# A change to a kernel

A Trainium2 kernel in raw Bass. Each change is traced through the code before it is run; then its result is given, and at the end why.

## The inputs

From the reference program:

~~~python
D_MODEL = 1024
BATCH = 1
SEQ = 256
DEPTH = 1
DEC_BATCH = 1
DEC_SEQ = 512
PAST_LEN = 128
RET_HEADS = 8
RET_DK = 64
RET_DV = 64
RET_WIDTH = RET_HEADS * RET_DV
RET_CHUNK = 128
ROPE_BASE = 10000.0
HG_HEADS = 4
HG_DK = 128
HG_DV = 128
HG_KDIM = HG_HEADS * HG_DK
HG_WIDTH = HG_HEADS * HG_DV
HG_CHUNK = 64
HG_SUB = 8
D_FF = 2816
CONV_W = 3
EPS = 1e-6
IN_SPLITS = (RET_HEADS * RET_DK, RET_HEADS * RET_DK, RET_WIDTH, RET_WIDTH,
             HG_KDIM, HG_KDIM, HG_KDIM, HG_WIDTH, HG_WIDTH, D_MODEL, D_MODEL)
D_IN = 2 * RET_HEADS * RET_DK + 2 * RET_WIDTH + 3 * HG_KDIM + 2 * HG_WIDTH + 2 * D_MODEL
F32 = jnp.float32
kernel_name = "hybrid_retention_hgrn2_convffn_encoder"
_drawn_inputs = setup_inputs
def setup_inputs(seed: int = 0) -> dict:
    key = jax.random.key(seed)
    ks = jax.random.split(key, 16)
    def dense(k, shape, fan_in):
        return jax.random.normal(k, shape, F32) * fan_in ** -0.5
    def gain(k, shape):
        return 1.0 + 0.02 * jax.random.normal(k, shape, F32)
    return {
        "x_prompt": jax.random.normal(ks[0], (BATCH, SEQ, D_MODEL), F32),
        "x_sample": jax.random.normal(ks[1], (DEC_BATCH, DEC_SEQ, D_MODEL), F32),
        "w_in": dense(ks[2], (DEPTH, D_MODEL, D_IN), D_MODEL),
        "lower_bounds": 0.1 * jax.random.normal(ks[3], (DEPTH + 1, 2, HG_KDIM), F32),
        "w_ret_norm": gain(ks[4], (DEPTH, RET_WIDTH)),
        "w_hg_norm": gain(ks[5], (DEPTH, HG_WIDTH)),
        "w_ret_up": dense(ks[6], (DEPTH, RET_WIDTH, D_MODEL), RET_WIDTH),
        "w_hg_up": dense(ks[7], (DEPTH, HG_WIDTH, D_MODEL), HG_WIDTH),
        "w_out": dense(ks[8], (DEPTH, D_MODEL, D_MODEL), D_MODEL),
        "norm_mix": gain(ks[9], (DEPTH, D_MODEL)),
        "norm_ffn": gain(ks[10], (DEPTH, D_MODEL)),
        "w_ffn_in": dense(ks[11], (DEPTH, D_MODEL, 2 * D_FF), D_MODEL),
        "conv_w": dense(ks[12], (DEPTH, CONV_W, D_FF), CONV_W),
        "conv_b": 0.01 * jax.random.normal(ks[13], (DEPTH, D_FF), F32),
        "w_ffn_down": dense(ks[14], (DEPTH, D_FF, D_MODEL), D_FF),
        "norm_final": gain(ks[15], (D_MODEL,)),
    }
def setup_inputs(seed=0):
    import zlib
    import numpy as np
    out = dict(_drawn_inputs(seed))
    spreads = {}
    factors = {'lower_bounds': 8.0,
     'w_ret_norm': 28.754,
     'w_hg_norm': 27.09,
     'norm_mix': 3.305,
     'norm_ffn': 14.338,
     'conv_b': 39.736,
     'norm_final': 8.191}
    for name, (base, spread) in spreads.items():
        noise = np.random.default_rng([zlib.crc32(name.encode()), seed]).standard_normal(out[name].shape)
        drawn = base * np.exp(spread * noise) if base else spread * noise
        out[name] = jnp.asarray(drawn.astype(out[name].dtype))
    for name, factor in factors.items():
        out[name] = (out[name] * factor).astype(out[name].dtype)
    return out
~~~

## The kernel

This version passes the check below. Parts that the changes do not touch are left out, as marked.

~~~python
from contextlib import ExitStack
import numpy as np
import concourse.bass as bass
from concourse import mybir
ALU = mybir.AluOpType
ACT = mybir.ActivationFunctionType
F32 = mybir.dt.float32
F32R = mybir.dt.float32r
U32 = mybir.dt.uint32
P = 128
D = 1024
KD = D // P
NS, NP = 512, 256
T = NS + NP
NT = T // P
# ... lines 16 to 19 left out
FF = 2816
NF = FF // P
EPS = 1e-6
STRIP = NS + 3 * P
UNIT = 1024
HALF = T // 2
HK = KD // 2
PIECE = UNIT // 2
# ... lines 28 to 31 left out
U_O0 = U_UP + 3 * KD
U_O1 = U_O0 + 4
U_D = U_O1 + 4
UNITS = U_D + NF
A11, A12, S2, S1, S3, A22, S4 = range(7)
def taken(lo, hi):
    out = []
    for i in range(lo, hi):
        behind = i > lo
        if i == 0:
            out += [(0, A11), (0, A12), (1, A11), (1, A12), (0, S2), (0, S1), (0, S3)]
            continue
        if i == 1:
            out += [(0, A22), (0, S4), (1, S2), (1, S1), (1, S3)]
            continue
        out += [(i, A11)] + [(i - 1, A22)] * behind + [(i, A12)] + [(i - 1, S4)] * behind + [(i, S2), (i, S1), (i, S3)]
    return out + [(hi - 1, A22), (hi - 1, S4)]
ORD, PLACE, UPLACE, FREED, PIECES = {}, {}, {}, {}, {}
# ... lines 50 to 52 left out
for _lo, _hi in CHUNKS:
    for _f in taken(_lo, _hi):
        ORD[_f], PLACE[_f], PIECES[_p], FREED[_p] = len(ORD), _p, _f, (True, len(ORD) + 1)
        _p += 1
    for _n in range(U_D + _lo, U_D + _hi):
        UPLACE[_n] = _p
        PIECES[_p], PIECES[_p + 1] = None, _n
        FREED[_p] = FREED[_p + 1] = (False, _n + 1)
        _p += 2
PLACES = _p
BASE = 2 * U_D
def raw_of(i):
# ... lines 65 to 76 stand in the diff
LEVELS = [1 << i for i in range(9)]
JOBS = ["hoT", "roT", "diag", 1, 2, 4, "hgT", 8, 16, 32, 64, 128, 256, "hgPV", "rvT"]
MERGED = ["roT", "diag", 1, 2, 4, 8, 16, 32, 64]
MOVED = ["hoT", "hgT", 128, 256, "hgPV", "rvT"]
GATED = [0, 1, 2, 4, 5, 6, 3, 7]
def strided(ap, offset, dims):
    return bass.AP(tensor=ap.tensor, offset=ap.offset + offset, ap=[list(ap.ap[0])] + dims)
def facing(ap, s, t0, n):
# ... lines 85 to 91 left out
def after(eng, sem, value):
    if not isinstance(value, int) or value > 0:
        eng.wait_ge(sem, value)
def at(i):
    return bass.ds(i, 1)
def build(nc, x_s, x_p, units, pairs, vec, w_final, ident_d, masks_d, rot_d, strips_d, y_s, y_p):
    with ExitStack() as ctx:
        def sem(name):
            return ctx.enter_context(nc.semaphore(name))
# ... lines 101 to 105 left out
        raw = persistent("raw", [P, 2, UNIT])
        ring = persistent("ring", [P, 8, 2, PIECE], F32R)
        ident = persistent("ident", [P, P])
        vecs = persistent("vecs", [P, V_N])
        stat = persistent("stat", [P, 4, NT])
        hn, x_in, xn, y32, junk = region(
            ("hn", [P, 2, KD, T], F32R),
            ("x_in", [P, NT, D], F32), ("xn0", [P, 2, D], F32), ("y32_0", [P, 2, D], F32), ("junk0", [P, D], F32))
        (_, oT, kdup, _, rot, masks, rgate, qsplit, otok, tree_t, tree_q, tree_k, qh, yc, pt, vT, hv, swp,
         sig, qT, klow, rv, strips, lb, lbt, hstat) = region(
            ("n0", [P, 2 * KD * T], F32),
            ("oT", [P, KD, T], F32), ("kdup", [P, 2, T], F32R), ("gap0", [P, 2048 - 2 * T], F32), ("rot", [P, 2, T], F32),
# ... lines 118 to 124 left out
        _, osq, _, kT = region(
            ("d0", [P, 2 * KD * T + KD * T + 2048 + 2 * T + 7 * P + T], F32), ("osq", [P, 2, T], F32),
            ("d1", [P, 10 * T], F32), ("kT", [P, T], F32))
        *_, gated, _, _, tg = region(
            ("n1", [P, 2 * KD * T], F32),
            ("a0", [P, KD, T], F32), ("a1", [P, 2048], F32), ("a2", [P, 2, T], F32), ("a3", [P, 7, P], F32),
            ("a4", [P, T], F32), ("a5", [P, 2, T], F32), ("a6", [P, 2, T], F32),
            ("gated", [P, 2, KD, T], F32R), ("a7", [P, 256], F32), ("a8", [P, 2, T], F32), ("tg", [P, 2, T], F32))
        _, merged = region(("n2", [P, 2 * KD * T], F32), ("merged", [P, 2, KD, T], F32R))
        h, hxn, hy = region(("h", [P, NT, D], F32), ("hxn", [P, 2, D], F32), ("hy", [P, 6, KD, P], F32))
        _, g, raw2, tb, u2, v2, cb, mid, af = region(
            ("b0", [P, NT, D], F32), ("g", [P, 2, 8, T], F32R), ("raw2", [P, 2, UNIT], F32), ("tb", [P, 2, PIECE], F32),
            ("u2", [P, 2, T], F32), ("v2", [P, T], F32), ("cb", [P, T], F32), ("mid", [P, HALF], F32),
            ("af", [P, 7, 2, HK, HALF], F32R))
        *_, wfin, junk2 = region(
            ("c0", [P, NT * D + 2 * 8 * T + 3072 + 4 * T + HALF], F32), ("wfin", [P, D], F32), ("junk2", [P, D], F32))
        _, sums0 = region(
            ("e0", [P, NT * D + 2 * 8 * T + 3072 + 4 * T + HALF], F32), ("sums0", [P, 7, 2, HK, HALF], F32))
        ps = ctx.enter_context(nc.psum_tensor("ps", [P, 8, 512], F32))
        psf = ps[:].rearrange("p b n -> p (b n)")
        x_ld = [sem(f"x_loaded{t}") for t in range(NT)]
        raw_ld = [sem("raw0_loaded"), sem("raw1_loaded")]
        vec_ld, mix_ld, strip_ld, fin_ld, out_st = sem("vec_loaded"), sem("mix_loaded"), sem("strip_loaded"), sem("fin_loaded"), sem("out_stored")
        h_ld = sem("h_loaded")
        hi_split, lo_split, unit_done = sem("hi_split"), sem("lo_split"), sem("unit_done")
        dfree = [sem("dense0_free"), sem("dense1_free")]
        sq_done, var_done, sd_done, xn_done, tr_done, y_done, yhi_done, ylo_done = (
            sem(n) for n in ("sq_done", "var_done", "sd_done", "xn_done", "tr_done", "y_done", "yhi_done", "ylo_done"))
        seeded = sem("root_seeded")
        lb_max, lb_exp = sem("lb_max"), sem("lb_exp")
        sg, sc = sem("sigmoid_done"), sem("sigmoid_used")
        vt_done, swap_done, rot_done = sem("vT_done"), sem("swap_done"), sem("rotary_done")
        kq_hi, kq_lo = sem("ret_hi"), sem("ret_lo")
        rs, rp, rpv, ro = sem("ret_scores"), sem("ret_decayed"), sem("ret_pv"), sem("ret_out")
        qk_done, q_up, k_up, yc_done = sem("qk_done"), sem("q_updated"), sem("k_updated"), sem("yc_done")
        mj, mg, mv = sem("mixer_job"), sem("mixer_merged"), sem("mixer_moved")
        sqh, veps, sdh, normed, ghi, glo = (
            sem(n) for n in ("head_sq", "head_var", "head_sd", "head_normed", "gated_hi", "gated_lo"))
        upf, m32, mhi, mlo = sem("up_free"), sem("merged32"), sem("merged_hi"), sem("merged_lo")
        w_done, h_up = sem("wout_done"), sem("h_updated")
        c_done, conv_done, gelu_done, g32_done, g_hi, g_lo = (
            sem(n) for n in ("centre_done", "conv_done", "gelu_done", "g32_done", "g_hi", "g_lo"))
# ... lines 167 to 181 stand in the diff
        def pieces(t):
            return t.rearrange("p (a n) -> p a n", a=2)
        BANK_A, BANK_C = (0, 6), 7
        def bank_e(i):
# ... lines 186 to 192 stand in the diff
            if x == PLAIN:
                return hy[:, HY[t]].rearrange("p (a k) n -> p a k n", a=2)
            a11, a12, a21, a22, second = token_blocks(t - 3)
            return {S3: a11, S4: a12, S1: a21, A22: a22, S2: second}[x]
        def form_place(o, x, b):
            t = TILES2[o]
            cols = slice((t % 3) * P, (t % 3 + 1) * P)
            return af[:, A11:A12 + 1, b, :, cols] if x == PLAIN else af[:, x, b, :, cols]
        def combine_tokens(eng, c, x, done, base):
            a11, a12, a21, a22, second = token_blocks(c)
            if x == S3:
                ins = eng.tensor_tensor(a11, a11, a21, ALU.subtract)
            elif x == S2:
                eng.wait_ge(done, base + 1)
                ins = eng.tensor_tensor(second, a22, a11, ALU.subtract)
            elif x == S1:
                eng.wait_ge(done, base + 1)
                ins = eng.tensor_tensor(a21, a21, a22, ALU.add)
            else:
                eng.wait_ge(done, base + 2)
                ins = eng.tensor_tensor(a12, a12, second, ALU.subtract)
# ... lines 214 to 216 left out
        def _(sp):
# ... lines 218 to 244 left out
            def load_pair(i, prior, plain):
                b = raw_of(i)
                if prior is not None:
                    sp.wait_ge(flo, ORD[prior, A22] + 1)
                else:
                    sp.wait_ge(lo_split, plain + 1)
                sp.dma_start(raws[b][:, 0, :], pairs[i, 0]).then_inc(pu_ld[b], 16)
                if prior is not None:
                    sp.wait_ge(flo, ORD[prior, S4] + 1)
                sp.dma_start(raws[b][:, 1, :], pairs[i, 1]).then_inc(pv_ld[b], 16)
            for lo, hi in CHUNKS:
                for i in range(lo, hi):
                    if i == 1:
                        sp.wait_ge(w_done, 2 * NT)
                        sp.dma_start(raw2[:, 0, :], pairs[i, 0]).then_inc(pu_ld[1], 16)
                        sp.dma_start(raw2[:, 1, :], pairs[i, 1]).then_inc(pv_ld[1], 16)
# ... lines 261 to 265 left out
                for n in range(U_D + lo, U_D + hi):
                    if n < U_D + lo + 2:
                        sp.wait_ge(flo, ORD[last_raw, S4] + 1)
# ... lines 269 to 271 left out
            sp.wait_ge(fdone, len(ORD))
# ... lines 273 to 280 left out
        def _(act):
            act.dma_start(vecs[:], vec).then_inc(vec_ld, 16)
            act.dma_start(ident[:], ident_d).then_inc(vec_ld, 16)
            def split_hi(n, slot):
                after(act, raw_ld[slot % 2], 8 * (n - slot % 2) + 16)
                after(act, unit_done, n - 3)
                act.activation(ring[:, 2 * slot:2 * slot + 2, 0, :], pieces(raw[:, slot % 2, :]), ACT.Copy).then_inc(hi_split, 1)
            def square(src, t, base, out):
                act.drain()
                act.activation(out, src, ACT.Square, accum_out=stat[:, 0, t:t + 1]).then_inc(sq_done, 1)
            def sqrt(t, base):
                act.wait_ge(var_done, base + t + 1)
                act.activation(stat[:, 2, t:t + 1], stat[:, 1, t:t + 1], ACT.Sqrt).then_inc(sd_done, 1)
            def norm_hi(t, base, y):
                act.wait_ge(y_done, base + t + 1)
                act.activation(hn[:, 0, :, t * P:(t + 1) * P], y[:, t % 2, :].rearrange("p (k n) -> p k n", k=KD),
                               ACT.Copy).then_inc(yhi_done, 1)
# ... lines 298 to 325 left out
            def free_dense(u):
                act.drain().then_inc(dfree[u % 2], 1)
            def copy_y(hd, level):
# ... lines 329 to 331 left out
                act.activation(strided(yc[:], 0, [[2 * level, T // (2 * level)], [level, 2], [1, level]]),
                               facing(tree_k[:], level, 0, T), ACT.Copy).then_inc(yc_done, 1)
# ... lines 334 to 340 left out
            def turn_v(hd, u, job_before):
                act.wait_ge(unit_done, U_MIX * hd + u + 1)
                after(act, mj, job_before)
                act.activation(vT[:], dense(u), ACT.Copy).then_inc(vt_done, 1)
                free_dense(u)
            def move(hd, job):
                act.wait_ge(mj, jobs_done(hd, job))
                src = pair(JOBS.index(job))
                if job == "hgT":
                    act.activation(hv[:], src[:, 0:T], ACT.Copy).then_inc(mv, 1)
                elif job == "rvT":
                    act.activation(rv[:], src[:, 0:T], ACT.Copy).then_inc(mv, 1)
                elif job == "hgPV":
                    act.activation(otok[:, 0, :], src[:, 0:T], ACT.Copy).then_inc(mv, 1)
                elif job == "hoT":
# ... lines 356 to 358 left out
                    act.activation(dst, src, ACT.Copy, scale=w).then_inc(mv, 1)
                elif job == 128:
# ... lines 361 to 363 left out
                    act.activation(pt[:, 4 * NS + P:4 * NS + 3 * P], src[:, NS:NS + 2 * P], ACT.Copy).then_inc(mv, 1)
                else:
                    act.activation(strided(pt[:], 2 * P, [[NS, 2], [1, 2 * P]]),
                                   strided(src, 0, [[2 * P, 2], [1, 2 * P]]), ACT.Copy)
                    act.activation(strided(pt[:], 2 * NS, [[NS, 2], [1, 2 * P]]),
                                   strided(src, 4 * P, [[2 * P, 2], [1, 2 * P]]), ACT.Copy).then_inc(mv, 1)
# ... lines 370 to 378 left out
            def ret_out(pr):
                act.wait_ge(rpv, 12 * pr + 12)
                act.activation(otok[:, 1, :], pair(1)[:, 0:T], ACT.Copy).then_inc(ro, 1)
                act.drain()
# ... lines 383 to 439 left out
            for i, tile in enumerate(GATED):
# ... lines 441 to 446 left out
                act.activation(gated[:, 0, tile, :], oT[:, tile, :], ACT.Copy).then_inc(ghi, 1)
            with act.Fori(0, 2) as i2:
                for jj in range(4):
# ... lines 450 to 459 left out
                    act.activation(merged[:, 0, at(j), :], tg[:, None, 0, :], ACT.Copy).then_inc(mhi, 1)
            for n in range(U_O0, U_O1):
                split_hi(n + 2, (n + 2) % 4)
            split_hi(U_O1 + 2, 2)
            split_hi(U_O1 + 3, 3)
            def hi_piece(i, x):
                if x in (A11, A12):
                    act.wait_ge(pu_ld[raw_of(i)], 16 * loads_of(i))
                elif x == S4:
                    act.wait_ge(pv_ld[raw_of(i)], 16 * loads_of(i))
                else:
# ... lines 471 to 477 stand in the diff
                await_place(act, p)
                await_place(act, p + 1)
                act.activation(ring[:, p % 8:p % 8 + 2, 0, :], pieces(raw[:, n % 2, :]), ACT.Copy).then_inc(hi_split, 1)
            hi_next = [BASE]
            def hi_upto(p):
                for q in range(hi_next[0], min(p, PLACES - 1) + 1):
                    if isinstance(PIECES[q], tuple):
                        hi_piece(*PIECES[q])
                    elif PIECES[q] is not None:
                        hi_unit(PIECES[q])
                    hi_next[0] = q + 1
            def hi_form(o, x):
                act.wait_ge(y_done, NT + o + 1)
                if x in SUMS and TILES2[o] == NT - 1:
                    act.wait_ge(s_last, SUMS.index(x) + 1)
                elif x in SUMS:
                    act.wait_ge(s_done, 4 * (TILES2[o] - 3) + SUMS.index(x) + 1)
                act.activation(form_place(o, x, 0), form_source(o, x), ACT.Copy).then_inc(fyhi, 1)
            for o in range(NT):
                t = TILES2[o]
                act.wait_ge(h_up, NT + o + 1)
                if o >= 2:
                    act.wait_ge(tr_done, NT + o - 1)
                act.drain()
# ... lines 502 to 507 stand in the diff
                    hi_upto(BASE + 1)
            def first_copy(i):
                act.wait_ge(fdone, ORD[i, A11] + 1)
                if i >= 2:
                    act.wait_ge(conv_done, i - 1)
                act.activation(u2[:, i % 2, 0:HALF], ps[:, BANK_A[i % 2], 0:HALF], ACT.Copy).then_inc(p1_cp, 1)
            def second_copy(i):
                act.wait_ge(fdone, ORD[i, S2] + 1)
                if i >= 1:
                    act.wait_ge(c12_dn, i)
                act.activation(mid[:], ps[:, BANK_A[i % 2], 0:HALF], ACT.Copy).then_inc(p12_cp, 1)
            def third_copy(i):
                act.wait_ge(fdone, ORD[i, S3] + 1)
                if i >= 1:
                    act.wait_ge(g32_done, i)
                act.activation(v2[:, HALF:T], ps[:, BANK_A[i % 2], 0:HALF], ACT.Copy).then_inc(p13_cp, 1)
            def centre(i):
                act.wait_ge(fdone, ORD[i, A22] + 1)
# ... lines 526 to 529 left out
                w, b = vecs[:, V_CONV + NF + i:V_CONV + NF + i + 1], vecs[:, V_CONV + 3 * NF + i:V_CONV + 3 * NF + i + 1]
                act.activation(u2[:, i % 2, HALF:T], bank, ACT.Copy)
                act.activation(cb[:, HALF:T], bank, ACT.Identity, bias=b, scale=w)
                act.activation(cb[:, 0:HALF], u2[:, i % 2, 0:HALF], ACT.Identity, bias=b, scale=w).then_inc(c_done, 1)
            def gelu(i):
                act.wait_ge(conv_done, i + 1)
                act.activation(cb[:], cb[:], ACT.Gelu_apprx_tanh).then_inc(gelu_done, 1)
            def gate_hi(i, lo):
                act.wait_ge(g32_done, i + 1)
# ... lines 539 to 560 stand in the diff
                    if i > 0:
                        first_copy(i)
                    if i > lo:
                        hi_upto(PLACE[i - 1, A22] + 6)
                        centre(i - 1)
                    hi_upto(PLACE[i, A12] + 6)
# ... lines 567 to 578 stand in the diff
                centre(hi - 1)
                gelu(hi - 1)
                gate_hi(hi - 1, lo)
                for n in range(U_D + lo, U_D + hi):
                    hi_upto(UPLACE[n] + 6)
            for t in range(NT):
                act.wait_ge(h_up, (2 + 2 * len(CHUNKS)) * NT - NT + t + 1)
                act.drain()
                act.activation(junk2[:], h[:, t, :], ACT.Square, accum_out=stat[:, 0, t:t + 1]).then_inc(sq_done, 1)
                act.wait_ge(var_done, 2 * NT + t + 1)
                act.activation(stat[:, 2, t:t + 1], stat[:, 1, t:t + 1], ACT.Sqrt).then_inc(sd_done, 1)
        @blk.vector
        def _(dve):
            def split_lo(n, slot):
                after(dve, hi_split, n + 1)
                dve.tensor_tensor(ring[:, 2 * slot:2 * slot + 2, 1, :], pieces(raw[:, slot % 2, :]),
                                  ring[:, 2 * slot:2 * slot + 2, 0, :].bitcast(F32), ALU.subtract).then_inc(lo_split, 1)
            def variance(t, base):
                dve.wait_ge(sq_done, base + t + 1)
                dve.tensor_scalar(stat[:, 1, t:t + 1], stat[:, 0, t:t + 1], 1.0 / D, EPS, ALU.mult,
                                  ALU.add).then_inc(var_done, 1)
            def scale(src, t, base, out):
                dve.wait_ge(sd_done, base + t + 1)
                dve.reciprocal(stat[:, 3, t:t + 1], stat[:, 2, t:t + 1])
                dve.drain()
                if t >= 2:
                    dve.wait_ge(tr_done, base + t - 1)
                dve.tensor_scalar(out[:, t % 2, :], src, stat[:, 3, t:t + 1], None, ALU.mult).then_inc(xn_done, 1)
            def weigh(t, base, col, bank, y):
                dve.wait_ge(tr_done, base + t + 1)
                y = y[:, t % 2, :].rearrange("p (k n) -> p k n", k=KD)
                dve.tensor_tensor(y,
                                  ps[:, bank:bank + 2, :].rearrange("p b (k n) -> p (b k) n", n=P),
                                  vecs[:, col:col + KD, None].broadcast_to([P, KD, P]), ALU.mult).then_inc(y_done, 1)
            def norm_low(t, base, y):
                dve.wait_ge(yhi_done, base + t + 1)
                y = y[:, t % 2, :].rearrange("p (k n) -> p k n", k=KD)
                dve.tensor_tensor(hn[:, 1, :, t * P:(t + 1) * P], y,
                                  hn[:, 0, :, t * P:(t + 1) * P].bitcast(F32), ALU.subtract).then_inc(ylo_done, 1)
                dve.drain()
# ... lines 619 to 622 left out
            for t in range(-2, NT + 1):
                if t + 2 < NT:
                    variance(t + 2, 0)
                if 0 <= t + 1 < NT:
                    scale(x_in[:, t + 1, :], t + 1, 0, xn)
# ... lines 628 to 635 left out
            dve.drain()
            dve.tensor_tensor(lb[:], lrow, lbt[:, 2:3, :].broadcast_to([P, 2, 8]), ALU.subtract).then_inc(lb_max, 1)
            dve.wait_ge(lb_exp, 1)
            dve.tensor_tensor(lbt[:, 2, :], lbt[:, 0, :], lbt[:, 1, :], ALU.add)
            dve.drain()
            dve.reciprocal(lbt[:, 1, :], lbt[:, 2, :])
            dve.drain()
            dve.tensor_tensor(lb[:, 0, :], lbt[:, 0, :], lbt[:, 1, :], ALU.mult)
            dve.drain()
            dve.tensor_scalar(lb[:, 1, :], lb[:, 0, :], -1.0, 1.0, ALU.mult, ALU.add)
            dve.drain()
# ... lines 647 to 650 left out
            def decay(pr, i):
# ... lines 652 to 657 left out
                dve.tensor_tensor(pt[:, (i % 4) * NS:(i % 4) * NS + width], ps[:, 4 + i % 2, 0:width],
                                  strips[:, a, c0:c0 + width], ALU.mult).then_inc(rp, 1)
            def ret_gate(i, u):
                dve.wait_ge(sg, i)
                dve.tensor_tensor(rgate[:], dense(u), sig[:, u % 2, :], ALU.mult).then_inc(sc, 1)
                dve.drain().then_inc(dfree[u % 2], 1)
            def hg_gate(hd, u):
                dve.wait_ge(sg, 17 + hd)
                dve.tensor_tensor(sig[:, u % 2, :], dense(u), sig[:, u % 2, :], ALU.mult)
                dve.drain().then_inc(dfree[u % 2], 1)
                dve.wait_ge(mv, moved_to(hd + 1, "hoT"))
                dve.tensor_tensor(oT[:, HEADS_H + hd, :], oT[:, HEADS_H + hd, :], sig[:, u % 2, :], ALU.mult).then_inc(sc, 1)
            groups = ((otok[:, 0, :].rearrange("p (c e) -> p c e", e=P), osq[:, 0, :].rearrange("p (c e) -> p c e", e=P), 0, NT, P),
                      (otok[:, 1, :].rearrange("p (c e) -> p c e", e=DK_R), osq[:, 1, :].rearrange("p (c e) -> p c e", e=DK_R), NT, 3 * NT, DK_R))
            def head_squares(pr):
# ... lines 673 to 675 left out
                dve.drain()
# ... lines 677 to 679 left out
            def head_norm(pr):
                dve.wait_ge(sdh, pr + 1)
                dve.reciprocal(hstat[:, 2, :], hstat[:, 1, :])
                dve.drain()
                for out, _, c0, c1, width in groups:
                    dve.tensor_tensor(out, out, hstat[:, 2, c0:c1, None].broadcast_to([P, c1 - c0, width]),
                                      ALU.mult).then_inc(normed, 1)
            def ret_finish(hd):
                dve.wait_ge(mj, jobs_done(hd, "roT"))
                pr = hd - 1
                if isinstance(hd, int):
                    dve.scalar_tensor_tensor(out=oT[:, pr, :], in0=pair(1)[:, 0:T], scalar=vecs[:, V_GATE + pr:V_GATE + hd],
                                             in1=rgate[:], op0=ALU.mult, op1=ALU.mult).then_inc(mg, 1)
                else:
                    dve.scalar_tensor_tensor(out=oT[:, at(pr), :], in0=pair(1)[:, None, 0:T],
                                             scalar=vecs[:, bass.ds(V_GATE + pr, 1)], in1=rgate[:, None, :],
                                             op0=ALU.mult, op1=ALU.mult).then_inc(mg, 1)
                dve.drain()
            def forget(hd, d):
# ... lines 699 to 702 left out
                dve.tensor_scalar(f, sig[:, d, :], cols[0], cols[1], ALU.mult, ALU.add).then_inc(sc, 1)
                dve.drain()
# ... lines 705 to 707 left out
            def queries(hd):
                dve.wait_ge(sg, 4 * hd + 3)
                dve.tensor_tensor(qh[:], dense(2), sig[:, 0, :], ALU.mult).then_inc(sc, 1)
                dve.drain().then_inc(dfree[0], 1)
                dve.tensor_tensor(tree_q[:], qh[:, None, :].broadcast_to([P, 2, T]),
                                  tree_t[:, 0:2 * T].rearrange("p (a n) -> p a n", a=2), ALU.mult).then_inc(q_up, 1)
# ... lines 714 to 716 left out
            def update(hd, s):
# ... lines 718 to 725 left out
                dve.tensor_tensor(keys, keys, strided(tree_t[:], c + nb + 1, [[2, n // (2 * s)], [-(nb + 1), 2], [0, s]]),
                                  ALU.mult).then_inc(k_up, 1)
# ... lines 728 to 730 left out
                dve.tensor_tensor(qs, qs, strided(tree_t[:], c + 1, [[2, n // (2 * s)], [nb - 1, 2], [0, s]]),
                                  ALU.mult).then_inc(q_up, 1)
                if s < 128:
# ... lines 734 to 736 left out
                    dve.drain()
            def merge(hd, job):
# ... lines 739 to 749 left out
                dve.drain()
# ... lines 751 to 757 left out
            def rotary(hd, u, i, dst):
# ... lines 759 to 761 left out
                dve.drain().then_inc(dfree[u % 2], 1)
# ... lines 763 to 839 left out
            for i, tile in enumerate(GATED):
# ... lines 841 to 843 left out
                dve.tensor_tensor(gated[:, 1, tile, :], oT[:, tile, :], gated[:, 0, tile, :].bitcast(F32),
                                  ALU.subtract).then_inc(glo, 1)
            dve.drain().then_inc(upf, 1)
            with dve.Fori(0, 2) as i2:
                for jj in range(4):
# ... lines 849 to 855 left out
                    dve.tensor_tensor(tg[:, 0, :], psf[:, 4 * 512:4 * 512 + T], sig[:, 0, :], ALU.mult).then_inc(sc, 1)
                    dve.tensor_tensor(tg[:, 1, :], psf[:, 6 * 512:6 * 512 + T], sig[:, 1, :], ALU.mult).then_inc(sc, 1)
                    dve.drain().then_inc(upf, 1)
                    dve.tensor_tensor(tg[:, 0, :], tg[:, 0, :], tg[:, 1, :], ALU.add).then_inc(m32, 1)
                    dve.wait_ge(mhi, j + 1)
                    dve.tensor_tensor(merged[:, 1, at(j), :], tg[:, None, 0, :], merged[:, 0, at(j), :].bitcast(F32),
                                      ALU.subtract).then_inc(mlo, 1)
                    dve.drain()
            def residual(t, half, bank):
                hs = h[:, t, 512 * half:512 * half + 512]
                return dve.tensor_tensor(hs, ps[:, bank, :], hs, ALU.add).then_inc(h_up, 1)
            for n in range(U_O0, U_O1):
                split_lo(n + 2, (n + 2) % 4)
            split_lo(U_O1 + 2, 2)
            dve.wait_ge(h_ld, 32)
            for t in range(NT):
                dve.wait_ge(w_done, t + 1)
                residual(t, 0, t)
# ... lines 874 to 903 stand in the diff
                for q in range(lo_next[0], min(p, PLACES - 1) + 1):
                    what = PIECES[q]
                    if isinstance(what, tuple):
                        i, x = what
                        lo_piece(i, x)
                    elif what is not None:
                        lo_unit(what)
                    lo_next[0] = q + 1
            def weigh2(o):
                dve.wait_ge(tr_done, NT + o + 1)
                dve.tensor_tensor(hy[:, HY[TILES2[o]]], ps[:, 4:6, :].rearrange("p b (k n) -> p (b k) n", n=P),
                                  vecs[:, V_FFN:V_FFN + KD, None].broadcast_to([P, KD, P]), ALU.mult).then_inc(y_done, 1)
                dve.drain()
            def lo_form(o, x):
                dve.wait_ge(fyhi, FORMS.index((o, x)) + 1)
                dve.tensor_tensor(form_place(o, x, 1), form_source(o, x), form_place(o, x, 0).bitcast(F32),
                                  ALU.subtract).then_inc(fylo, 1)
            for o in range(NT):
                dve.wait_ge(w_done, NT + o + 1)
                residual(TILES2[o], 1, (6 + o) % 8)
                if o > 0:
                    weigh2(o - 1)
# ... lines 926 to 934 stand in the diff
                if o == NT - 2:
                    lo_upto(BASE + 1)
            def join_first(i):
                dve.wait_ge(fdone, ORD[i, A12] + 1)
                dve.wait_ge(p1_cp, i + 1)
                u = u2[:, i % 2, 0:HALF]
                dve.tensor_tensor(u, ps[:, bank_e(i), 0:HALF], u, ALU.add).then_inc(c11_dn, 1)
            def join_last(i):
                dve.wait_ge(fdone, ORD[i, S4] + 1)
                dve.wait_ge(p12_cp, i + 1)
                dve.tensor_tensor(v2[:, 0:HALF], ps[:, BANK_C, 0:HALF], mid[:], ALU.add).then_inc(c12_dn, 1)
            def join_third(i):
                dve.wait_ge(fdone, ORD[i, S3] + 1)
                dve.wait_ge(p13_cp, i + 1)
                dve.tensor_tensor(v2[:, HALF:T], ps[:, BANK_C, 0:HALF], v2[:, HALF:T], ALU.add).then_inc(c22_dn, 1)
            def conv(i):
                dve.wait_ge(c_done, i + 1)
                for tap, to, frm in ((0, 1, 0), (2, 0, 1)):
                    for c0, w in GROUPS:
                        cs = cb[:, c0 + to:c0 + to + w - 1]
                        ins = dve.scalar_tensor_tensor(
                            out=cs, in0=u2[:, i % 2, c0 + frm:c0 + frm + w - 1],
                            scalar=vecs[:, V_CONV + tap * NF + i:V_CONV + tap * NF + i + 1], in1=cs,
                            op0=ALU.mult, op1=ALU.add)
                    if tap == 0:
                        dve.drain()
                ins.then_inc(conv_done, 1)
            def gate(i):
                dve.wait_ge(gelu_done, i + 1)
                dve.wait_ge(c12_dn, i + 1)
                dve.wait_ge(c22_dn, i + 1)
                dve.tensor_tensor(cb[:], cb[:], v2[:], ALU.mult).then_inc(g32_done, 1)
# ... lines 967 to 999 stand in the diff
                    if i > lo:
                        lo_upto(PLACE[i - 1, A22] + 5)
                    lo_upto(PLACE[i, A12] + 5)
                    if i > 0:
                        join_first(i)
                    if i > lo:
                        lo_upto(PLACE[i - 1, S4] + 5)
                        join_last(i - 1)
                        conv(i - 1)
                    lo_upto(PLACE[i, S2] + 5)
                    lo_upto(PLACE[i, S1] + 5)
                    if i > lo:
                        gate(i - 1)
                    lo_upto(PLACE[i, S3] + 5)
# ... lines 1014 to 1016 left out
                lo_upto(PLACE[hi - 1, A22] + 5)
                lo_upto(PLACE[hi - 1, S4] + 5)
# ... lines 1019 to 1023 left out
                for n in range(U_D + lo, U_D + hi):
                    lo_upto(UPLACE[n] + 5)
# ... lines 1026 to 1034 left out
            for t in range(NT):
# ... lines 1036 to 1039 left out
                dve.reciprocal(stat[:, 3, t:t + 1], stat[:, 2, t:t + 1])
                dve.drain()
                dve.scalar_tensor_tensor(out=h[:, t, :], in0=h[:, t, :], scalar=stat[:, 3, t:t + 1], in1=wfin[:],
                                         op0=ALU.mult, op1=ALU.mult).then_inc(out_rdy, 1)
        @blk.gpsimd
        def _(pool):
            def combine(i, x):
                r = raws[raw_of(i)]
                b11, b21, b12, b22 = r[:, 0, 0:PIECE], r[:, 0, PIECE:UNIT], r[:, 1, 0:PIECE], r[:, 1, PIECE:UNIT]
                if x == S1:
                    pool.wait_ge(pu_ld[raw_of(i)], 16 * loads_of(i))
                    pool.wait_ge(pv_ld[raw_of(i)], 16 * loads_of(i))
                    pool.wait_ge(t_done, 4 * i)
                    pool.wait_ge(flo, ORD[i - 1, S1] + 1)
                    ins = pool.tensor_tensor(tb[:, 0, :], b12, b11, ALU.subtract)
                elif x == S3:
                    pool.wait_ge(t_done, 4 * i + 1)
                    ins = pool.tensor_tensor(b12, b22, b12, ALU.subtract)
                elif x == S2:
                    pool.wait_ge(t_done, 4 * i + 1)
                    pool.wait_ge(flo, ORD[i - 1, A22] + 1)
                    ins = pool.tensor_tensor(tb[:, 1, :], b22, tb[:, 0, :], ALU.subtract)
                else:
                    pool.wait_ge(t_done, 4 * i + 3)
# ... lines 1064 to 1073 stand in the diff
        def _(pe):
            def transposes(src, bank, t, base):
                pe.wait_ge(xn_done, base + t + 1)
                for k in range(KD):
                    ins = pe.transpose(ps[:, bank + k // 4, (k % 4) * P:(k % 4 + 1) * P],
                                       src[:, t % 2, k * P:(k + 1) * P], ident[:])
                ins.then_inc(tr_done, 1)
            pe.wait_ge(vec_ld, 32)
            def first_transposes(t):
                if t >= 2:
                    pe.wait_ge(y_done, t - 1)
# ... lines 1085 to 1087 left out
            def passes(out, piece, w0, w1, m, mt, cols, start, stop, stationary_w=True):
                for i, (a, b) in enumerate(((0, 0), (0, 1), (1, 0))):
                    w = ring[:, piece, a, w0:w1]
# ... lines 1091 to 1094 left out
            def part(n, slot, bank, i):
# ... lines 1096 to 1098 left out
                for k in ks:
                    ins = passes(ps[:, bank + (i >= 4), 0:w], 2 * slot + k // HK, k % HK * P, k % HK * P + P, hn, k, (c0, c0 + w),
                                 k == 0, k == KD - 1)
# ... lines 1102 to 1133 left out
            def job(hd, what, first=False):
# ... lines 1135 to 1140 left out
                elif first and j < 4:
                    pe.wait_ge(y_done, NT)
# ... lines 1143 to 1235 left out
            with pe.Fori(0, 2) as i2:
                for jj in range(4):
# ... lines 1238 to 1244 left out
                    pe.wait_ge(glo, KD)
# ... lines 1246 to 1257 left out
            for k in range(KD):
# ... lines 1259 to 1261 left out
                pe.wait_ge(mlo, k + 1)
                for t in range(NT):
                    if k == 0 and t == 4:
                        pe.wait_ge(upf, KD + 1)
# ... lines 1266 to 1268 left out
                if k == KD - 1:
                    pe.drain().then_inc(unit_done, 1)
                elif k % 2 == 1:
                    ins.then_inc(unit_done, 1)
            def second_transposes(o):
                if o > 0:
                    pe.wait_ge(y_done, NT + o)
                transposes(hxn, 4, o, NT)
            for o, t in enumerate(TILES2):
# ... lines 1278 to 1287 left out
                if o == NT - 1:
                    pe.drain().then_inc(unit_done, 1)
# ... lines 1290 to 1293 left out
            def product(i, x, bank, first):
                p = PLACE[i, x] % 8
                pe.wait_ge(flo, ORD[i, x] + 1)
# ... lines 1297 to 1307 left out
            def ffn(lo, hi, c):
                for i in range(lo, hi):
                    bank = BANK_A[i % 2]
                    if i == 0:
                        pe.wait_ge(h_up, NT + 4)
                        pe.wait_ge(fylo, FORMS.index((3, PLAIN)) + 1)
# ... lines 1314 to 1325 left out
                    if i > lo:
                        if i == 1:
                            pe.wait_ge(fylo, FORMS.index((5, A22)) + 1)
# ... lines 1329 to 1334 left out
                    if i > lo:
                        if i == 1:
                            pe.wait_ge(fylo, FORMS.index((5, S4)) + 1)
                        pair_end2(i - 1)
                    if i == 0:
                        pe.wait_ge(fylo, FORMS.index((5, S2)) + 1)
# ... lines 1341 to 1344 left out
                    elif i == 0:
                        pe.wait_ge(fylo, FORMS.index((5, S1)) + 1)
                    product(i, S1, BANK_C, True)
                    if i == 0:
                        pe.wait_ge(fylo, FORMS.index((5, S3)) + 1)
# ... lines 1350 to 1353 left out
            def down(u0, u1, c, by_token):
# ... lines 1355 to 1357 left out
                for half in range(2):
                    for n in range(u0 if half == 0 else mid_unit, mid_unit if half == 0 else u1 - by_token):
# ... lines 1360 to 1381 left out
                        if last:
                            pe.drain().then_inc(unit_done, 1)
# ... lines 1384 to 1460 left out
~~~

## The check

Each version is built for the chip and then run in the instruction-level simulator with its race detector on. The run must end, and the outputs must be finite and agree with the reference within bounds. A version can fail by a data race, a semaphore race, a deadlock, NaN or inf, wrong values, a read of memory that it has not written, or a refusal by the build. The simulator fills memory that was never written with NaN and refuses most reads of bytes that still belong to an earlier tile.

## Change 1, to the kernel above

~~~diff
--- before.py
+++ after.py
@@ -65,12 +65,12 @@
     return (i + (i >= CHUNKS[0][1])) % 2
 def loads_of(i):
     return sum(raw_of(j) == raw_of(i) for j in range(i + 1))
-TILES2 = (0, 1, 3, 2, 4, 5)
-HY = {0: 0, 1: 1, 3: 2, 2: 3, 4: 0, 5: 4}
+TILES2 = (0, 3, 1, 2, 4, 5)
+HY = {0: 0, 3: 1, 1: 2, 2: 3, 4: 0, 5: 4}
 PLAIN = -1
-FORMS = [(0, PLAIN), (1, PLAIN), (2, A22), (2, S3), (2, S2), (2, S1), (2, S4), (3, PLAIN),
-         (4, A22), (4, S3), (4, S2), (5, S2), (4, S1), (5, S1), (5, S3), (5, A22), (4, S4), (5, S4)]
-FORMS_AT = {1: FORMS[0:1], 2: FORMS[1:2], 3: FORMS[2:5], 4: FORMS[5:8]}
+FORMS = [(0, PLAIN), (1, A22), (1, S3), (1, S2), (1, S1), (1, S4), (2, PLAIN), (3, PLAIN),
+         (4, S2), (5, S2), (4, S1), (5, S1), (4, S3), (5, S3), (4, A22), (5, A22), (4, S4), (5, S4)]
+FORMS_AT = {1: FORMS[0:1], 2: FORMS[1:4], 3: FORMS[4:7], 4: FORMS[7:8]}
 SUMS = (S3, S2, S1, S4)
 V_MIX, V_FFN, V_GATE, V_CONV, V_LB = 0, 8, 16, 24, 24 + 4 * NF
 V_N = V_LB + 16
@@ -167,15 +167,21 @@
         pu_ld = [sem("pair_u_loaded0"), sem("pair_u_loaded1")]
         pv_ld = [sem("pair_v_loaded0"), sem("pair_v_loaded1")]
         fhi, flo, fdone, t_done = sem("piece_hi"), sem("piece_lo"), sem("product_done"), sem("weights_combined")
-        s_done, s_last, fyhi, fylo = sem("tokens_combined"), sem("last_tokens_combined"), sem("forms_hi"), sem("forms_lo")
+        rec_done, s_done, s_last, fyhi, fylo = sem("reciprocal_done"), sem("tokens_combined"), sem("last_tokens_combined"), sem("forms_hi"), sem("forms_lo")
         p1_cp, p12_cp, p13_cp = sem("first_copied"), sem("second_copied"), sem("third_copied")
         c11_dn, c22_dn, c12_dn = sem("c11_done"), sem("c22_done"), sem("c12_done")
         dn, out_rdy = sem("down_done"), sem("out_ready")
         raws = (raw, raw2)
         def source(i, x):
             r = raws[raw_of(i)]
+            if i == 0 and x in FIRST:
+                return FIRST[x]
             return {A11: r[:, 0, 0:PIECE], A12: r[:, 0, PIECE:UNIT], S4: r[:, 1, PIECE:UNIT], S3: r[:, 1, 0:PIECE],
                     S1: tb[:, 0, :], S2: tb[:, 1, :], A22: tb[:, 1, :]}[x]
+        FIRST = {S1: sums0[:, S4, 0, :, 2 * P:3 * P], S2: sums0[:, S4, 1, :, 2 * P:3 * P], A22: sums0[:, A22, 0, :, 2 * P:3 * P]}
+        def place_of(i, x, a):
+            place = ring[:, PLACE[i, x] % 8, a, :]
+            return place.rearrange("p (a n) -> p a n", a=HK) if i == 0 and x in FIRST else place
         def await_place(eng, p):
             product, count = FREED[p - 8]
             eng.wait_ge(fdone if product else unit_done, count)
@@ -186,7 +192,7 @@
             return 2 if i == 1 else 1
         def token_blocks(c):
             t = c + 3
-            second = (sums0[:, A22, 1, :, 2 * P:3 * P], hy[:, 2, 0:HK], hy[:, 5, 0:HK])[c]
+            second = (sums0[:, A22, 1, :, 2 * P:3 * P], hy[:, 1, 0:HK], hy[:, 5, 0:HK])[c]
             return hy[:, HY[c], 0:HK], hy[:, HY[c], HK:KD], hy[:, HY[t], 0:HK], hy[:, HY[t], HK:KD], second
         def form_source(o, x):
             t = TILES2[o]
@@ -471,7 +477,7 @@
                     act.wait_ge(t_done, 4 * i + (S1, S3, S2, A22).index(x) + 1)
                 p = PLACE[i, x]
                 await_place(act, p)
-                act.activation(ring[:, p % 8, 0, :], source(i, x), ACT.Copy).then_inc(fhi, 1)
+                act.activation(place_of(i, x, 0), source(i, x), ACT.Copy).then_inc(fhi, 1)
             def hi_unit(n):
                 act.wait_ge(raw_ld[n % 2], 8 * (n - n % 2) + 16)
                 p = UPLACE[n]
@@ -502,6 +508,8 @@
                 act.activation(hxn[:, o % 2, :], h[:, t, :], ACT.Square, accum_out=stat[:, 0, o:o + 1]).then_inc(sq_done, 1)
                 act.wait_ge(var_done, NT + o + 1)
                 act.activation(stat[:, 2, o:o + 1], stat[:, 1, o:o + 1], ACT.Sqrt).then_inc(sd_done, 1)
+                act.wait_ge(rec_done, o + 1)
+                act.activation(hxn[:, o % 2, :], h[:, t, :], ACT.Copy, scale=stat[:, 3, o:o + 1]).then_inc(xn_done, 1)
                 for form in FORMS_AT.get(o, ()):
                     hi_form(*form)
                 if o == NT - 2:
@@ -539,22 +547,25 @@
                 if lo > 0:
                     act.wait_ge(unit_done, U_D + lo)
                 act.activation(g[:, 0, i - lo, :], cb[:], ACT.Copy).then_inc(g_hi, 1)
-            hi_form(4, A22)
-            hi_upto(BASE + 2)
-            hi_form(4, S3)
             hi_upto(BASE + 3)
             hi_form(4, S2)
+            hi_upto(BASE + 4)
             first_copy(0)
             hi_form(5, S2)
-            hi_upto(BASE + 4)
             hi_form(4, S1)
+            hi_upto(BASE + 5)
             hi_form(5, S1)
-            hi_upto(BASE + 5)
+            hi_form(4, S3)
             hi_form(5, S3)
             hi_upto(BASE + 6)
+            second_copy(0)
+            hi_form(4, A22)
             hi_form(5, A22)
+            hi_upto(BASE + 7)
             hi_form(4, S4)
             hi_form(5, S4)
+            hi_upto(BASE + 8)
+            third_copy(0)
             for lo, hi in CHUNKS:
                 for i in range(lo, hi):
                     hi_upto(PLACE[i, A11] + 6)
@@ -567,12 +578,14 @@
                     if i > lo:
                         hi_upto(PLACE[i - 1, S4] + 6)
                     hi_upto(PLACE[i, S2] + 6)
-                    second_copy(i)
+                    if i > 0:
+                        second_copy(i)
                     if i > lo:
                         gelu(i - 1)
                     hi_upto(PLACE[i, S1] + 6)
                     hi_upto(PLACE[i, S3] + 6)
-                    third_copy(i)
+                    if i > 0:
+                        third_copy(i)
                     if i > lo:
                         gate_hi(i - 1, lo)
                 hi_upto(PLACE[hi - 1, A22] + 6)
@@ -874,30 +887,26 @@
             split_lo(U_O1 + 3, 3)
             def lo_piece(i, x):
                 dve.wait_ge(fhi, ORD[i, x] + 1)
-                p = PLACE[i, x] % 8
-                dve.tensor_tensor(ring[:, p, 1, :], source(i, x), ring[:, p, 0, :].bitcast(F32), ALU.subtract).then_inc(flo, 1)
+                dve.tensor_tensor(place_of(i, x, 1), source(i, x), place_of(i, x, 0).bitcast(F32), ALU.subtract).then_inc(flo, 1)
             def lo_unit(n):
                 dve.wait_ge(hi_split, n + 1)
                 p = UPLACE[n] % 8
                 dve.tensor_tensor(ring[:, p:p + 2, 1, :], pieces(raw[:, n % 2, :]), ring[:, p:p + 2, 0, :].bitcast(F32),
                                   ALU.subtract).then_inc(lo_split, 1)
-            def combine_first(x):
-                r = raws[raw_of(0)]
-                b11, b21, b12, b22 = r[:, 0, 0:PIECE], r[:, 0, PIECE:UNIT], r[:, 1, 0:PIECE], r[:, 1, PIECE:UNIT]
+            def combine_second(x):
+                r = raws[raw_of(1)]
+                b11, b12, b22 = r[:, 0, 0:PIECE], r[:, 1, 0:PIECE], r[:, 1, PIECE:UNIT]
                 if x == S1:
-                    dve.wait_ge(pu_ld[raw_of(0)], 16)
-                    dve.wait_ge(pv_ld[raw_of(0)], 16)
+                    dve.wait_ge(pu_ld[raw_of(1)], 16)
+                    dve.wait_ge(pv_ld[raw_of(1)], 16)
+                    dve.wait_ge(t_done, 4)
                     ins = dve.tensor_tensor(tb[:, 0, :], b12, b11, ALU.subtract)
                 elif x == S3:
-                    dve.wait_ge(t_done, 1)
+                    dve.wait_ge(t_done, 5)
                     ins = dve.tensor_tensor(b12, b22, b12, ALU.subtract)
-                elif x == S2:
-                    dve.wait_ge(t_done, 1)
+                else:
+                    dve.wait_ge(t_done, 5)
                     ins = dve.tensor_tensor(tb[:, 1, :], b22, tb[:, 0, :], ALU.subtract)
-                else:
-                    dve.wait_ge(t_done, 3)
-                    dve.wait_ge(flo, ORD[0, S2] + 1)
-                    ins = dve.tensor_tensor(tb[:, 1, :], b21, tb[:, 1, :], ALU.subtract)
                 ins.then_inc(t_done, 1)
             lo_next = [BASE]
             def lo_upto(p):
@@ -926,9 +935,7 @@
                 dve.wait_ge(sq_done, NT + o + 1)
                 dve.tensor_scalar(stat[:, 1, o:o + 1], stat[:, 0, o:o + 1], 1.0 / D, EPS, ALU.mult, ALU.add).then_inc(var_done, 1)
                 dve.wait_ge(sd_done, NT + o + 1)
-                dve.reciprocal(stat[:, 3, o:o + 1], stat[:, 2, o:o + 1])
-                dve.drain()
-                dve.tensor_scalar(hxn[:, o % 2, :], h[:, TILES2[o], :], stat[:, 3, o:o + 1], None, ALU.mult).then_inc(xn_done, 1)
+                dve.reciprocal(stat[:, 3, o:o + 1], stat[:, 2, o:o + 1]).then_inc(rec_done, 1)
                 for form in FORMS_AT.get(o, ()):
                     lo_form(*form)
                 dve.drain()
@@ -967,33 +974,33 @@
             def gate_lo(i, lo):
                 dve.wait_ge(g_hi, i + 1)
                 dve.tensor_tensor(g[:, 1, i - lo, :], cb[:], g[:, 0, i - lo, :].bitcast(F32), ALU.subtract).then_inc(g_lo, 1)
-            combine_first(S1)
-            combine_first(S3)
             for x in SUMS:
                 combine_tokens(dve, 1, x, s_done, 4)
-            lo_form(4, A22)
-            lo_form(4, S3)
-            lo_upto(BASE + 2)
+            lo_upto(BASE + 3)
             weigh2(5)
             combine_tokens(dve, 2, S3, s_last, 0)
             combine_tokens(dve, 2, S2, s_last, 0)
-            combine_first(S2)
-            lo_upto(BASE + 3)
+            lo_upto(BASE + 4)
             lo_form(4, S2)
             lo_form(5, S2)
             combine_tokens(dve, 2, S1, s_last, 0)
-            lo_upto(BASE + 4)
+            lo_upto(BASE + 5)
             lo_form(4, S1)
             lo_form(5, S1)
-            lo_upto(BASE + 5)
+            lo_upto(BASE + 6)
+            lo_form(4, S3)
+            lo_form(5, S3)
             combine_tokens(dve, 2, S4, s_last, 0)
-            lo_form(5, S3)
-            lo_upto(BASE + 6)
-            combine_first(A22)
+            lo_upto(BASE + 7)
+            lo_form(4, A22)
             lo_form(5, A22)
             join_first(0)
+            lo_upto(BASE + 8)
             lo_form(4, S4)
             lo_form(5, S4)
+            combine_second(S1)
+            combine_second(S3)
+            combine_second(S2)
             for c, (lo, hi) in enumerate(CHUNKS):
                 for i in range(lo, hi):
                     lo_upto(PLACE[i, A11] + 5)
@@ -1064,10 +1071,24 @@
                     pool.wait_ge(flo, ORD[i, S2] + 1)
                     ins = pool.tensor_tensor(tb[:, 1, :], b21, tb[:, 1, :], ALU.subtract)
                 ins.then_inc(t_done, 1)
-            pool.wait_ge(y_done, NT + 3)
+            def blocks(t):
+                return t.rearrange("p (a n) -> p a n", a=HK)
+            r = raws[raw_of(0)]
+            b11, b21, b12, b22 = (blocks(r[:, a, b * PIECE:b * PIECE + PIECE]) for a in range(2) for b in range(2))
+            pool.wait_ge(mlo, KD)
+            pool.wait_ge(pu_ld[raw_of(0)], 16)
+            pool.wait_ge(pv_ld[raw_of(0)], 16)
+            pool.tensor_tensor(FIRST[S1], b12, b11, ALU.subtract).then_inc(t_done, 1)
+            pool.wait_ge(t_done, 1)
+            pool.tensor_tensor(b12, b22, b12, ALU.subtract).then_inc(t_done, 1)
+            pool.tensor_tensor(FIRST[S2], b22, FIRST[S1], ALU.subtract).then_inc(t_done, 1)
+            pool.wait_ge(t_done, 3)
+            pool.tensor_tensor(FIRST[A22], b21, FIRST[S2], ALU.subtract).then_inc(t_done, 1)
+            pool.wait_ge(y_done, NT + 2)
             for x in SUMS:
                 combine_tokens(pool, 0, x, s_done, 0)
-            for i in range(1, NF):
+            combine(1, A22)
+            for i in range(2, NF):
                 for x in (S1, S3, S2, A22):
                     combine(i, x)
         @blk.tensor
~~~

### Trace

1. The diff in order.
 - TILES2, HY, FORMS, FORMS_AT: token tile 3 moves to o = 1; the hy slots and form order change.
 - Semaphore rec_done is added; `source`, FIRST and place_of put pair 0's S1, S2 and A22 weights in corners of sums0.
 - token_blocks: `second` for c = 1 becomes hy slot 1.
 - ACT hi_piece writes through place_of; ACT now performs the scaling into hxn and increments xn_done.
 - The ACT prologue is reordered, with second_copy(0) and third_copy(0) hoisted and guarded in the loop.
 - DVE: lo_piece uses place_of; combine_first becomes combine_second for pair 1; the reciprocal increments rec_done; the prologue is reordered.
 - Pool: it computes pair 0's four combinations, then tokens c = 0, then combine(1, A22), then pairs 2 onward.

2. Tile order and hy slots. The o sequence gives t = 0, 3, 1, 2, 4, 5 in slots 0, 1, 2, 3, 0, 4. Does the pool's in-place S3 on token 0 clobber `(0, PLAIN)`? Pool waits `y_done, NT + 2`, which weigh2(1) posts in DVE trip o = 2. lo_form(0, PLAIN) ran in trip 1, after its fyhi wait, and a DVE drain follows it. Closed: both readers of slot 0 finish before NT + 2.

3. Slot reuse. weigh2(4) overwrites slot 0 in DVE trip 5, and c = 1 writes `second` in hy[:, 1, 0:HK] afterwards. Slot 0 held the c = 0 S3 and S4 results, slot 1 the S1 result. FORMS_AT[2] and [3] consume them: (1, A22), (1, S3), (1, S2), then (1, S1), (1, S4). DVE performs those lo forms by trip 3, each after the corresponding fyhi count, with a drain. Both overwrites come later on DVE.

4. The hxn move. For trip o, ACT writes Square into hxn[o % 2], posts sq_done, waits var_done (DVE waits sq_done first), takes Sqrt and posts sd_done. DVE's reciprocal posts rec_done = o + 1, for which ACT waits before `ACT.Copy, scale=stat[:, 3, o:o + 1]`. The Square is complete by then, through sq_done to var_done. The pointer scale is a legal ACT operand. xn_done reaches NT + o + 1 as the transposes expect, and hxn reuse keeps the `tr_done, NT + o - 1` wait. This closes.

5. Form counts. After the loop, FORMS runs (4,S2), (5,S2), (4,S1), (5,S1), (4,S3), (5,S3), (4,A22), (5,A22), (4,S4), (5,S4). Both the ACT and DVE prologues issue exactly that sequence, so the `fylo` indices on PE name the right forms. The first i = 0 wait, (3, PLAIN), is count 8, and FORMS_AT supplies 1 + 3 + 3 + 1 = 8.

6. Places. taken(0, hi) begins (0,A11), (0,A12), (1,A11), (1,A12), (0,S2), (0,S1), (0,S3), (0,A22), (0,S4). hi_next starts at BASE, so they stand at BASE + 0 to BASE + 8; (0,S2) is +4, (0,S1) is +5, (0,S3) is +6 and (0,A22) is +7. The initial `_p` line is left out, but hi_upto indexes PIECES from BASE.

7. Does sums0 share bytes with af? e0 is NT*D + 2*8*T + 3072 + 4*T + HALF. Before af stand b0 (NT*D), g (2*8*T), raw2 plus tb (2048 + 1024), u2, v2 and cb (4*T), and mid (HALF). The offsets and shapes are equal, so sums0[:, x, b] is af[:, x, b]. The corner 2P:3P belongs to tokens with t % 3 = 2, thus t = 2 and t = 5.

8. Who else writes the corners? Token 2 is PLAIN and writes only A11 and A12. Token 5 (o = 5) writes `form_place(5, S4, 0)`, which is FIRST[S1], `form_place(5, S4, 1)`, which is FIRST[S2], and `form_place(5, A22, 0)`, which is FIRST[A22]. Each must follow the last read of the weight there.

9. The S4 corners: hi_form(5, S4) waits s_last 4, which DVE posts in combine_tokens(2, S4) after lo_upto(BASE + 6). Pieces +4 and +5, hi and lo, were read before that. FIRST[S1] and FIRST[S2] are dead; this closes. FIRST[S2] is also read by pool for A22, and (5, S4)'s hi half touches only FIRST[S1]; the lo half comes after lo_upto(BASE + 8), whose earlier +7 piece needs t_done 4.

10. The A22 corner. ACT's lines in order are:
 `hi_upto(BASE + 6)`, `second_copy(0)`, `hi_form(4, A22)`, `hi_form(5, A22)`, `hi_upto(BASE + 7)`.
 Has FIRST[A22] been read before hi_form(5, A22) stores into af[:, A22, 0, :, 2P:3P]? Its hi reader is hi_piece(0, A22) at BASE + 7, the next ACT activation. Its lo reader is DVE's lo_upto(BASE + 7), which needs that fhi. Neither has run. A22 is not in SUMS, so hi_form(5, A22) waits only `y_done, NT + 6`, posted by weigh2(5). The store goes ahead and the weight combination is lost.

11. Is the new read at least ordered behind that store? hi_piece(0, A22) waits `t_done, 4` (pool's count) and await_place(BASE + 7), a count for earlier use of the ring slot. hi_form's increment is on fyhi, which ACT does not wait for here, and no drain stands between. So an ACT write of sums0/af bytes is followed directly by an ACT read of them with no completion wait. The Trainium skill on VectorE reports that same-engine read-after-write is not made safe by issue order, including a ScalarE result used by the next op; the kernel elsewhere puts `act.drain()` between such pairs. This is an unordered access on every schedule. If it were ordered, piece (0, A22) would carry token data rather than weights and the FFN values would be wrong.

12. Could a hang come first? second_copy(0) needs fdone for (0, S2), whose forms (4, S2) and (5, S2) and lo piece +4 come earlier on DVE. lo_upto(BASE + 7) needs only ACT work that waits on y_done. third_copy(0) needs (0, S3), with its forms earlier in both queues. No cycle shows in the printed lines.

13. Pool's early start waits `mlo, KD`. FIRST[A22] covers part of the old tg and the buffer before it; the last tg readers are the DVE subtraction that posts mlo and the ACT copy before it. In-place b12 follows t_done 1. t_done runs 4 by pool, 5 to 7 by DVE's combine_second after waiting for 4, then 8 by combine(1, A22) after waiting for 7. This closes.

14. Weighing: the hy slots, semaphore counts and rec_done chain hold. The A22 corner does not: hi_form(5, A22) overwrites FIRST[A22] ahead of its only readers, and the next ACT read has no ordering with that write. The race detector should report that pair before any output is compared; wrong values are the consequence if it did not. The forecast is a data race.

Verdict before the run: it fails with a data race (chance of passing: 6 in 100).

### Result

The version failed with a data race.

~~~text
RaceCondition: Single-core race (core 0)
READ(sums0) without proper synchronization with prior op WRITE(af) which is Activation instruction #327, but this READ is only synchronized with Activation instructions through #318.
Prior Instruction I-1110 : ACT Activation wait:S[y_done]>=12 out=[dt.float32r@af_set+15616:[[21504, 128], [384, 4], [1, 128]]] in=[dt.float32@hy_set+4608:[[6144, 128], [1, 512]], 0, 1, 0] func=ActivationFunctionType.Copy  update:S[forms_hi]++1
Current Instruction I-1113 : ACT Activation wait:S[unit_done]>=68 out=[dt.float32r@ring_set+7168:[[8192, 128], [1, 512]]] in=[dt.float32@sums0_set+15616:[[21504, 128], [384, 4], [1, 128]], 0, 1, 0] func=ActivationFunctionType.Copy  update:S[piece_hi]++1
~~~

## Trying a fix

Step 10 found this: I-1110 is `hi_form(5, A22)`, storing at af+15616, and I-1113 is `hi_piece(0, A22)`, reading the same corner of sums0. A repair that leaves `FIRST[A22]` in this corner must put both of its reads, ACT's and DVE's, before that store.

~~~diff
--- before.py
+++ after.py
@@ -561,6 +561,7 @@
             second_copy(0)
             hi_form(4, A22)
+            hi_upto(BASE + 7)
+            act.wait_ge(flo, ORD[0, A22] + 1)
             hi_form(5, A22)
-            hi_upto(BASE + 7)
             hi_form(4, S4)
             hi_form(5, S4)
~~~

ACT now reads the weights first, and `flo` at 8 shows that DVE's subtraction has read them too. DVE reaches `lo_upto(BASE + 7)` before it needs `fyhi` of (4, A22) or (5, A22), so the new wait closes no cycle, and FORMS keeps its order. The S4 corners are already guarded by `s_last` and `t_done`. The remaining risk is a later fault that this stop hid, likely in left-out PE lines; a pass is more probable. Chance of passing: 83 in 100.

The patched version passed the check.

The run confirms the repair, which cures the fault: both halves of piece (0, A22) are made before `hi_form(5, A22)` stores. The version was not run on a chip. It gives up issuing that form ahead of piece +7. The move and the wait were tested only together. No other place needs mending.

## Why change 1 failed

The rule: a store into bytes that another view holds must come after their last readers, on every engine, because sums0 and af start at equal offsets. Before the change, pair 0's A22 came from `tb[:, 1, :]`, so the early form was harmless. A drain alone would have delivered token data. A chip would be harmed, as the code settles: token values, or a mixture, replace weights (not run).

The trace in hindsight. The trace's forecast of a data race was right. Step 10 decided it, and step 11 named the exact pair.

Step 12 is false in "needs only ACT work that waits on y_done": `hi_upto(BASE + 7)` also stands behind `second_copy(0)`, which waits for fdone, and its piece waits for t_done 4 and unit_done 68. Its finding of no cycle rested partly on left-out PE lines; the passing run settles that doubt for the patched order.

Step 9's "this closes" for FIRST[S1] rested on ACT's wait for s_last 4, which comes from a later DVE compute instruction and so covers the lo piece before it, with no ACT wait on flo. The failing run stopped before testing it. In the patched version the wait for flo 8 precedes `hi_form(5, S4)` and counts piece (0, S1) too, so the pass does not test the wait for s_last 4 alone.

To carry over. When scratch data is placed in corners of a buffer that another view fills later, list each corner's last reader on every engine and check that the overwriting store is issued after those on its own engine, with a wait or an explicit drain that covers them, and waits for those on the others.
